# A change to a kernel

A Trainium2 kernel in raw Bass. Each change is traced through the code before it is run; then its result is given, and at the end why.

## The inputs

From the reference program:

~~~python
D_MODEL = 1024
BATCH = 1
SEQ = 512
DEPTH = 1
HEAD_DIM = 64
DIL_CONFIGS = ((128, 1), (512, 4), (2048, 16))
N_DIL_GROUPS = 3
DIL_HEADS = 4
DIL_WIDTH = DIL_HEADS * HEAD_DIM
MOBA_HEADS = 8
MOBA_WIDTH = MOBA_HEADS * HEAD_DIM
MOBA_BLOCK = 256
MOBA_TOPK = 3
MOBA_QCHUNK = 16
RMS_EPS = 1e-6
NEG_INF = -1e30
SPLIT_SIZES = (N_DIL_GROUPS * 3 * DIL_WIDTH, DIL_WIDTH, 3 * MOBA_WIDTH, MOBA_WIDTH, D_MODEL, D_MODEL)
IN_COLS = N_DIL_GROUPS * 3 * DIL_WIDTH + DIL_WIDTH + 4 * MOBA_WIDTH + 2 * D_MODEL
kernel_name = 'hybrid_dilated_moba_gated'
_drawn_inputs = setup_inputs
def setup_inputs(seed: int = 0) -> dict:
    key = jax.random.key(seed)
    ks = jax.random.split(key, 8)
    x = jax.random.normal(ks[0], (BATCH, SEQ, D_MODEL), jnp.float32)
    norm_g = 1.0 + 0.05 * jax.random.normal(ks[1], (DEPTH, D_MODEL), jnp.float32)
    w_in = jax.random.normal(ks[2], (DEPTH, D_MODEL, IN_COLS), jnp.float32) * D_MODEL ** -0.5
    b_merge = 0.1 * jax.random.normal(ks[3], (DEPTH, 2 * D_MODEL), jnp.float32)
    w_pa = jax.random.normal(ks[4], (DEPTH, DIL_WIDTH, D_MODEL), jnp.float32) * DIL_WIDTH ** -0.5
    w_pb = jax.random.normal(ks[5], (DEPTH, MOBA_WIDTH, D_MODEL), jnp.float32) * MOBA_WIDTH ** -0.5
    w_out = jax.random.normal(ks[6], (DEPTH, D_MODEL, D_MODEL), jnp.float32) * D_MODEL ** -0.5
    final_g = 1.0 + 0.05 * jax.random.normal(ks[7], (D_MODEL,), jnp.float32)
    return {'x': x, 'norm_g': norm_g, 'w_in': w_in, 'b_merge': b_merge,
            'w_pa': w_pa, 'w_pb': w_pb, 'w_out': w_out, 'final_g': final_g}
def setup_inputs(seed=0):
    import zlib
    import numpy as np
    out = dict(_drawn_inputs(seed))
    spreads = {}
    factors = {'norm_g': 3.942, 'b_merge': 8.0}
    for name, (base, spread) in spreads.items():
        noise = np.random.default_rng([zlib.crc32(name.encode()), seed]).standard_normal(out[name].shape)
        drawn = base * np.exp(spread * noise) if base else spread * noise
        out[name] = jnp.asarray(drawn.astype(out[name].dtype))
    for name, factor in factors.items():
        out[name] = (out[name] * factor).astype(out[name].dtype)
    return out
~~~

## The kernel

This version passes the check below. Parts that the changes do not touch are left out, as marked.

~~~python
from contextlib import ExitStack
import concourse.bass as bass
from concourse import mybir
import numpy as np
F32 = mybir.dt.float32
F32R = mybir.dt.float32r
I32 = mybir.dt.int32
ALU = mybir.AluOpType
ACT = mybir.ActivationFunctionType
AX = mybir.AxisListType
P = 128
SEQ = 512
D = 1024
TT = SEQ // P
KT_D = D // P
HD = 64
HU = 4
# ... lines 18 to 32 left out
C_RB = C_RA + D
# ... lines 34 to 44 left out
ND = D // P
# ... lines 46 to 87 left out
HALVED = 2
# ... lines 89 to 159 left out
HEADS = []
# ... lines 161 to 193 left out
def hybrid_layer_program(nc, x, norm_g, w_in, b_merge, w_pa, w_pb, w_out, final_g, out):
# ... lines 195 to 197 left out
    with top:
        def sb(name, shape, dt, stack=top):
            return stack.enter_context(nc.sbuf_tensor(name, shape, dt))
        def sem(name):
            return top.enter_context(nc.semaphore(name))
# ... lines 203 to 228 left out
        rstd = sb("rstd", [P, 2 * TT], F32)
# ... lines 230 to 233 left out
        fg = sb("fg", [P, D], F32)
# ... lines 235 to 238 left out
        xs = sb("xs", [P, TT, D], F32, xstack)
        squares = sb("squares", [P, TT, D], F32, xstack)
# ... lines 241 to 254 left out
        o_lows = sb("o_lows", [HD, SEQ], F32, astack)
        o_full = sb("o_full", [P, 4, SEQ], F32, astack)
        zf = sb("zf", [P, 6, SEQ], F32, astack)
        dil_T = sb("dil_T", [P, 2, SEQ], F32, astack)
        stats = sb("stats", [P, TT, NDIL * 8], F32, astack)
        stats3 = sb("stats3", [P, NDIL * TT, NDIL, 8], F32, astack)
        gmin = sb("gmin", [P, NDIL * TT, HU], F32, astack)
        gdif = sb("gdif", [P, NDIL * TT, NDIL, HU], F32, astack)
        gexp = sb("gexp", [P, NDIL * TT, NDIL, HU], F32, astack)
        gsum = sb("gsum", [P, NDIL * TT, NDIL, HU], F32, astack)
        gtot = sb("gtot", [P, NDIL * TT, HU], F32, astack)
        grec = sb("grec", [P, NDIL * TT, HU], F32, astack)
        coef = sb("coef", [P, NDIL * TT, HU], F32, astack)
        fmin = sb("fmin", [P, 2 * HU, TT], F32, astack)
        fsum = sb("fsum", [P, 2 * HU, TT], F32, astack)
        frec = sb("frec", [P, 2 * HU, TT], F32, astack)
        V_rows = sb("V_rows", [P, TT, UW], F32, astack)
        astack.close()
        hstack.close()
        wo_mid = sb("wo_mid", [P, 4, 2, D], F32R)
        with ExitStack() as stack:
            gate_first = sb("gate_first", [P, 4, SEQ], F32, stack)
        merged_first = sb("merged_first", [P, 4, SEQ], F32R)
        first_copy = sb("first_copy", [P, 256], F32)
        u_two = sb("u_two", [P, 256], F32)
        sstack = ExitStack()
        folded = sb("folded", [P, 4, 2, 4, 256], F32R, sstack)
        sstack.close()
        wo_last = sb("wo_last", [P, 2, 2, D], F32R)
        res = sb("res", [P, 2, D], F32)
        weighted = sb("weighted", [P, 2, D], F32)
        with ExitStack() as stack:
            gates = sb("gates", [P, 2 * NSEV, SEQ], F32, stack)
        merged_rest = sb("merged_rest", [P, 2 * NSEV, SEQ], F32R)
        u_three = sb("u_three", [P, 256], F32)
        unused = sb("unused", [P, 1280], F32)
        wo_first = sb("wo_first", [P, 2, 2, D], F32R)
        ps = top.enter_context(nc.psum_tensor("ps", [P, 8, 512], F32))
        def ybank(d):
            return TB if d == ND - 1 else SB
        SB, TB, PVB, MB = 2, 4, 6, 7
        TURN_BANKS = [TB, TB + 1, MB]
        OUT_BANKS = [6, 7, 0, 1, 2, 3, 4, 5, 6]
        PRODUCT_BANKS = [0, 1, PVB, MB]
        FOLDED = {1: 1, 2: 0, 3: 2, 6: 3}
        SUM_AT = {1: 2, 2: 1, 3: 3, 5: 4}
        x_in = [sem(f"x_in{i}") for i in range(TT)]
        vec_in = sem("vec_in")
        fg_in = sem("fg_in")
        raw_in = [sem(f"raw_in{i}") for i in range(NRAW)]
        first_half_in = [sem(f"first_half_in{i}") for i in range(2)]
        const_step = sem("const_step")
        consts_ready = sem("consts_ready")
        squared = sem("squared")
        act_chain = sem("act_chain")
        dve_chain = sem("dve_chain")
        var_ready = sem("var_ready")
        rstd_ready = sem("rstd_ready")
        x_scaled = sem("x_scaled")
        x_scaled_low = sem("x_scaled_low")
        first_hi = sem("first_hi")
        first_lo = sem("first_lo")
        vecs_turned = sem("vecs_turned")
        gb_ready = sem("gb_ready")
        x_turned = sem("x_turned")
        hT_hi_ready = sem("hT_hi_ready")
        hT_lo_ready = sem("hT_lo_ready")
        hi_ready = sem("hi_ready")
        lo_ready = sem("lo_ready")
        sum_ready = sem("sum_ready")
        lo_by_vector = sem("lo_by_vector")
        folds_out = sem("folds_out")
        folds_in = [sem(f"folds_in{i}") for i in range(4)]
        folded_full = [sem(f"folded_full{i}") for i in range(4)]
        folded_hi = [sem(f"folded_hi{i}") for i in range(4)]
        folded_lo = [sem(f"folded_lo{i}") for i in range(4)]
        consumed = sem("consumed")
        first_copied = sem("first_copied")
        u_two_ready = sem("u_two_ready")
        u_three_ready = sem("u_three_ready")
        c11_ready = sem("c11_ready")
        u_four_ready = sem("u_four_ready")
        c12_ready = sem("c12_ready")
        c21_ready = sem("c21_ready")
        c22_ready = sem("c22_ready")
        gate_ready = sem("gate_ready")
        taken = [first_copied, u_two_ready, c22_ready, u_three_ready, c11_ready, c21_ready, c12_ready]
        projected = sem("projected")
        proj_taken = [sem(f"proj_taken{b}") for b in range(2)]
        split_hi = sem("split_hi")
        k_low = sem("k_low")
        stacked = sem("stacked")
        k_copied = [sem(f"k_copied{j}") for j in range(2)]
        z_tanh = sem("z_tanh")
        misc_ready = sem("misc_ready")
        misc_taken = sem("misc_taken")
        scored = sem("scored")
        masked = sem("masked")
        min_ready = sem("min_ready")
        exp_ready = sem("exp_ready")
        turned = sem("turned")
        turn_taken = [sem(f"turn_taken{b}") for b in range(3)]
        valued = sem("valued")
        v_split_hi = sem("v_split_hi")
        turned_hi = sem("turned_hi")
        frec_ready = sem("frec_ready")
        normed = sem("normed")
        o_lows_ready = sem("o_lows_ready")
        values_taken = sem("values_taken")
        v_rows_ready = sem("v_rows_ready")
        v_placed = sem("v_placed")
        moba_gated = sem("moba_gated")
        stats_out = sem("stats_out")
        stats_in = sem("stats_in")
        gdif_ready = sem("gdif_ready")
        gexp_ready = sem("gexp_ready")
        coef_ready = sem("coef_ready")
        o_scaled = sem("o_scaled")
        dil_gated = sem("dil_gated")
        gated_hi = sem("gated_hi")
# ... lines 375 to 452 left out
        def raw_out(k):
            return raw[:, LOAD_OF[("out", k // 2)] % NRAW, D * (k % 2):D * (k % 2) + D]
# ... lines 455 to 481 left out
        def before_in_place(n):
            last = HEADS[HU * (n // 6 - 1) + 2 * (n % 2) + 1]
            return last.s0 + len(last.fills)
# ... lines 485 to 498 left out
        def _(sp):
            for i in range(TT):
                sp.dma_start(xs[:, i, :], x_t[:, i, :]).then_inc(x_in[i], 16)
# ... lines 502 to 555 left out
                    sp.wait_ge(folds_out, 64)
                    sp.wait_ge(scored, _s)
                    for m in (1, 0, 2):
                        load_fold(m)
                if (k, c) == ("r", 0):
                    sp.wait_ge(valued, NH)
                    load_fold(3)
            sp.wait_ge(masked, _s)
            sp.dma_start(fg[:, :], final_g.partition_broadcast(P)).then_inc(fg_in, 16)
            sp.wait_ge(consumed, R_DONE)
            for i in range(2):
                sp.dma_start(res[:, i, :], x_t[:, i, :]).then_inc(res_in[i], 16)
            for i in range(TT):
                for e, g in ((0, groups_of(i)[0]), (1, groups_of(i)[-1])):
                    half = slice(512 * e, 512 * e + 512)
                    sp.wait_ge(out_done, g + 1)
                    sp.dma_start(out_t[:, i, half], weighted[:, i % 2, half]).then_inc(stored[i % 2], 16)
                if i + 2 < TT:
                    sp.wait_ge(res_squared, groups_of(i)[-1] + 1)
                    sp.wait_ge(weighed, groups_of(i)[-1] + 1)
                    sp.dma_start(res[:, i % 2, :], x_t[:, i + 2, :]).then_inc(res_in[i % 2], 16)
            for b in range(2):
                sp.wait_ge(stored[b], 16 * TT)
        @block.gpsimd
        def _(pool):
            steps = [0]
            def link(ins):
                ins.then_inc(const_step, 1)
                steps[0] += 1
                pool.wait_ge(const_step, steps[0])
            link(nc.gpsimd.memset(ident[:], 0.0))
            nc.gpsimd.affine_select(out=ident[:], in_=ident[:], compare_op=ALU.not_equal, fill=1.0, base=0,
                                    pattern=[[-1, P]], channel_multiplier=1).then_inc(consts_ready, 1)
            pool.wait_ge(consts_ready, 1)
            def lows(n):
                pool.wait_ge(hi_ready, n + 1)
                s, count = raw_waits(("w", n // 2), n % 2)
                pool.wait_ge(s, count)
                if n >= NRING:
                    pool.wait_ge(projected, n - 2)
                src, kt = raw_half(n)
                nc.gpsimd.tensor_tensor(ring(w_lo, n, kt), src, ring(w_hi, n, kt).bitcast(F32),
                                        ALU.subtract).then_inc(lo_ready, 1)
            link(nc.gpsimd.iota(d_full[:], [[-1, 512]], base=384, channel_multiplier=1,
                                allow_small_or_imprecise_dtypes=True))
            link(nc.gpsimd.affine_select(out=d_full[:], in_=d_full[:], compare_op=ALU.is_ge, fill=BIG, base=384,
                                         pattern=[[-1, 512]], channel_multiplier=1))
            band = d_band[:].rearrange("p (a c) -> p a c", a=2)
            link(nc.gpsimd.iota(band, [[0, 2], [-1, 256]], base=P, channel_multiplier=1,
                                allow_small_or_imprecise_dtypes=True))
            link(nc.gpsimd.affine_select(out=band, in_=band, compare_op=ALU.is_ge, fill=BIG, base=P,
                                         pattern=[[0, 2], [-1, 256]], channel_multiplier=1))
            link(nc.gpsimd.affine_select(out=band, in_=band, compare_op=ALU.is_ge, fill=BIG, base=0,
                                         pattern=[[0, 2], [1, 256]], channel_multiplier=-1))
            link(nc.gpsimd.iota(d_quad[:], [[-4, P]], base=0, channel_multiplier=4,
                                allow_small_or_imprecise_dtypes=True))
            link(nc.gpsimd.affine_select(out=d_quad[:], in_=d_quad[:], compare_op=ALU.is_ge, fill=BIG, base=0,
# ... lines 613 to 618 stand in the diff
            pool.wait_ge(first_half_in[0], 16)
            nc.gpsimd.tensor_copy(hi[:, low_k, :], src[:, low_k, :]).then_inc(first_hi, 1)
            nc.gpsimd.tensor_copy(hi[:, high_k, :], src[:, high_k, :]).then_inc(hi_ready, 1)
            pool.wait_ge(hi_ready, 1)
            nc.gpsimd.tensor_tensor(lo[:, high_k, :], src[:, high_k, :], hi[:, high_k, :].bitcast(F32),
                                    ALU.subtract).then_inc(lo_ready, 1)
            pool.wait_ge(first_half_in[1], 16)
            src, kt = raw_half(1)
            nc.gpsimd.tensor_copy(ring(w_hi, 1, kt), src).then_inc(hi_ready, 1)
            def normalise(h):
                pool.wait_ge(frec_ready, h.n - NDIL * HU + 1)
                for i, (at, n) in enumerate(h.rows):
                    row = probs[:, h.n % 2, at:at + n]
                    nc.gpsimd.tensor_tensor(row, row, frec[:, h.n - NDIL * HU, i:i + 1].broadcast_to([P, n]),
                                            ALU.mult).then_inc(normed, 1)
            def scale_group(g):
                pool.wait_ge(values_taken, HU * (g + 1))
                pool.wait_ge(coef_ready, NDIL)
                o = o_dil[:, g, :, :].rearrange("p t (h c) -> p (t h) c", c=HD)
                c = coef[:, TT * g:TT * g + TT, :].rearrange("p t h -> p (t h)")
                nc.gpsimd.tensor_tensor(o, o, c.unsqueeze(2).broadcast_to([P, TT * HU, HD]),
                                        ALU.mult).then_inc(o_scaled, 1)
            def add_residue_groups():
                quad, hexa = (o_dil[:, g, :, :].rearrange("p t c -> p (t c)") for g in (QUAD, HEX))
                pool.wait_ge(o_scaled, NDIL)
                nc.gpsimd.tensor_tensor(quad, quad, hexa, ALU.add).then_inc(o_scaled, 1)
            def split_low(item):
                pool.wait_ge(hi_ready, split_count(item))
                if item[0] == "wo":
                    k = item[1]
                    nc.gpsimd.tensor_tensor(wo("lo", k), raw_out(k), wo("hi", k).bitcast(F32),
                                            ALU.subtract).then_inc(lo_ready, 1)
                    return
                o = OP_OF[item]
                slot_free_wait(pool, o)
                nc.gpsimd.tensor_tensor(slot_of(w_lo, o), op_source(item), slot_of(w_hi, o).bitcast(F32),
                                        ALU.subtract).then_inc(lo_ready, 1)
            for n in range(1, NS):
                if n - 2 in TURNS and HEADS[TURNS[n - 2]].kind == FULL:
                    normalise(HEADS[TURNS[n - 2]])
                lows(n)
                for g in range(NDIL):
                    if n - 2 == SCALED[g]:
                        scale_group(g)
                if n - 2 == SCALED[HEX]:
                    add_residue_groups()
            for item in SPLITS:
                if item not in VLOWS:
                    split_low(item)
        @block.tensor
        def _(pe):
            pe.wait_ge(consts_ready, 1)
            for _ in range(WARM):
                pe.matmul(ps[:, 0, 0:P], ident[:, :], ident[:, :], start=True, stop=True)
            for i in range(TT):
                if i < HALVED:
                    pe.wait_ge(x_scaled, i + 1)
                else:
                    pe.wait_ge(x_scaled_low, i - HALVED + 1)
                for k in range(KT_D):
                    if i >= HALVED and k == KT_D // 2:
                        pe.wait_ge(x_scaled, i + 1)
                    if i == 1 and k == 7:
                        pe.wait_ge(gb_ready, 1)
                    last = pe.transpose(ps[:, k, P * i:P * i + P], xs[:, i, P * k:P * k + P], ident[:, :])
                    if i == TT - 1:
                        last.then_inc(x_turned, 1)
                if i == 0:
                    pe.wait_ge(vec_in, 32)
                    pe.transpose(ps[:, 7, SEQ - 24:SEQ], vecs[:, :], ident[0:24, 0:24]).then_inc(vecs_turned, 1)
            def weights_wait(n):
                pe.wait_ge(hi_ready, n + 1)
                pe.wait_ge(lo_ready, n + 1)
            def term(out, k, kts, wh, wl, hh, hl, hh_count=0):
                if hh_count:
                    pe.wait_ge(hT_hi_ready, hh_count)
                pe.matmul(out, wh, hh, start=(k == 0), stop=False)
                pe.matmul(out, wl, hh, start=False, stop=False)
                if hh_count:
                    pe.wait_ge(hT_lo_ready, hh_count)
                return pe.matmul(out, wh, hl, start=False, stop=(k == kts - 1))
            def step_pieces(n):
                kind = step_kind(n)
                def start():
                    if n == 0:
                        pe.wait_ge(first_hi, 1)
                        pe.wait_ge(first_lo, 1)
                    else:
                        weights_wait(n)
                    if kind == "v":
                        weights_wait(n // 2 * 2 + 1)
                    if last_user(n) is not None:
                        proj_taken_wait(pe, last_user(n))
                def column_tile(k):
                    if n == 1 and k == 0:
                        pe.wait_ge(hT_lo_ready, 2)
                    if n == 0 and k == 0:
                        pe.wait_ge(hT_lo_ready, 1)
                    if n == 0 and k == FIRST_K:
                        weights_wait(0)
                    last = term(ps[:, pbank(n), :], k, KT_D, ring(w_hi, n, KT_D)[:, k, :],
                                ring(w_lo, n, KT_D)[:, k, :], hT_hi[:, k, :], hT_lo[:, k, :],
                                hh_count=k + 1 if n == 0 else 0)
                    if k == KT_D - 1:
                        last.then_inc(projected, 1)
                def value_rows(i, ks):
                    t = 2 * (n % 2) + i
                    for k in ks:
                        hh, hl = (h[:, k, P * t:P * t + P] for h in (hT_hi, hT_lo))
                        wh, wl = (pair_ring(w, n)[:, :, P * k:P * k + P] for w in (w_hi, w_lo))
                        o = ps[:, pbank(n), UW * i:UW * i + UW].rearrange("p (j c) -> p j c", j=2)
                        pe.matmul(o, hh, wh, start=(k == 0), stop=False)
                        pe.matmul(o, hl, wh, start=False, stop=False)
                        last = pe.matmul(o, hh, wl, start=False, stop=(k == KT_D - 1))
                    if i == 1 and ks[-1] == KT_D - 1:
                        last.then_inc(projected, 1)
                if kind == "v":
                    pieces = [lambda i=i, k=k: value_rows(i, [k, k + 1]) for i in range(2) for k in range(0, KT_D, 2)]
                else:
# ... lines 738 to 742 left out
            def turn_misc(m, c, g):
# ... lines 744 to 749 left out
                for t in range(TT):
                    last = pe.transpose(ps[:, MB, P * t:P * t + P], o_dil[:, g, t, P * c:P * c + P], ident[:, :])
                last.then_inc(misc_ready, 1)
            def scores(h, f):
# ... lines 754 to 760 left out
                for i, at, k0, nk in h.fills[f][2]:
                    rows = slice(P * i, P * i + P)
                    if h.kind in RESIDUE:
                        last = pe.matmul(bank[:, at:at + 2 * nk].rearrange("p (a c) -> p a c", a=2),
                                         QTs[:, h.local, rows], KTs[:, h.local, :, k0:k0 + nk],
                                         start=True, stop=True)
                    else:
                        nk = max(nk, 256)
                        for part in range(2):
                            last = pe.matmul(bank[:, at:at + nk], QTs[:, h.local, rows],
                                             KTs[:, h.local, part, k0:k0 + nk], start=(part == 0), stop=(part == 1))
                last.then_inc(scored, 1)
            def turns(h, f):
# ... lines 774 to 780 left out
                for b, (i, _, at) in enumerate(h.blocks[4 * f:4 * f + 4]):
# ... lines 782 to 785 left out
                    last = pe.transpose(ps[:, TURN_BANKS[bank], P * b:P * b + P],
                                        probs[:, h.n % 2, at:at + P], ident[:, :])
                last.then_inc(turned, 1)
            def values(h):
# ... lines 790 to 798 left out
                if h.kind == FULL:
                    for kt, (at, n) in enumerate(T_KEYS):
                        for t in (pT_hi, pT_lo):
                            last = pe.matmul(ps[:, PVB, SEQ - n:SEQ],
# ... lines 803 to 805 left out
                    last.then_inc(valued, 1)
                    return
                V = V_odd if h.unit % 2 else V_even
                for i in range(TT):
                    mine = [(b, kt) for b, (q, kt, _) in enumerate(h.blocks) if q == i]
                    for b, kt in mine:
                        last = pe.matmul(ps[:, PVB, HD * i:HD * i + HD], probsT[:, P * b:P * b + P],
                                         V[:, kt, HD * h.local:HD * h.local + HD],
                                         start=((b, kt) == mine[0]), stop=((b, kt) == mine[-1]))
                last.then_inc(valued, 1)
# ... lines 816 to 839 left out
            def product(o):
# ... lines 841 to 863 left out
                for k in range(4):
                    pe.matmul(out, wh[:, k, :], hh[:, k, :], start=(k == 0), stop=False)
                    pe.matmul(out, wh[:, k, :], hl[:, k, :], start=False, stop=False)
                    last = pe.matmul(out, wl[:, k, :], hh[:, k, :], start=False, stop=(k == 3))
                last.then_inc(consumed, 1)
            def branches(o):
# ... lines 870 to 883 left out
                for e in range(3):
                    k = 3 * half + e
                    b = k >= 2
                    last = term(ps[:, ybank(d) + b, :], k - 2 * b, 4 if b else 2, wh[:, e, :], wl[:, e, :],
                                gat_hi[:, k, :], gat_lo[:, k, :])
                last.then_inc(consumed, 1)
            for o, op in enumerate(OPS):
                (product if op[0] == "r" else branches)(o)
            for i in range(TT):
# ... lines 893 to 904 left out
                for k, g in order:
# ... lines 906 to 914 left out
                    pe.matmul(o, mh, wo("hi", k)[:, cols], start=(k == 0), stop=False)
                    pe.matmul(o, mh, wo("lo", k)[:, cols], start=False, stop=False)
                    last = pe.matmul(o, ml, wo("hi", k)[:, cols], start=False, stop=(k == KT_D - 1))
                    if k == KT_D - 1:
                        last.then_inc(out_ready, 1)
        @block.scalar
        def _(act):
            def highs(n):
                s, count = raw_waits(("w", n // 2), n % 2)
                act.wait_ge(s, count)
                if n == 2:
                    act.wait_ge(hi_ready, 2)
                if n >= NRING:
                    act.wait_ge(projected, n - 2)
                src, kt = raw_half(n)
                nc.scalar.copy(ring(w_hi, n, kt), src).then_inc(hi_ready, 1)
            def split_high(item):
                s, count = raw_waits(("out", item[1] // 2) if item[0] == "wo" else
                                     item[:2])
                act.wait_ge(s, count)
                if item[0] == "wo":
                    k = item[1]
                    if k < 2:
                        act.wait_ge(gated_lo, 6)
                        act.wait_ge(valued, NH)
                    else:
                        act.wait_ge(consumed, R_DONE)
                    nc.scalar.copy(wo("hi", k), raw_out(k)).then_inc(hi_ready, 1)
                    return
                if item[0] == "r" and item[2] in SUM_AT:
                    act.wait_ge(sum_ready, 4 * item[1] + SUM_AT[item[2]])
                o = OP_OF[item]
                slot_free_wait(act, o)
                nc.scalar.copy(slot_of(w_hi, o), op_source(item)).then_inc(hi_ready, 1)
            def fold_high(n):
                act.wait_ge(folded_full[n], 2 if n % 2 else 3)
                nc.scalar.copy(folded_early[:, n, 0, :, :], fold_full(n)).then_inc(folded_hi[n], 1)
            def prepare(o):
                for item in SPLITS:
                    if DUE[item] == o:
                        split_high(item)
            act.dma_start(vecs[0:8, :], norm_g.rearrange("l (k p) -> (l k) p", p=P)).then_inc(vec_in, 16)
            act.dma_start(vecs[8:24, :], b_merge.rearrange("l (k p) -> (l k) p", p=P)).then_inc(vec_in, 16)
            act.wait_ge(consts_ready, 1)
            nc.scalar.activation(unread[:], ident[:, 0:1], ACT.Sqrt)
            def square_rows(i, n):
                act.wait_ge(x_in[i], 16)
                nc.scalar.activation(squares[:, i, 0:n], xs[:, i, 0:n], ACT.Square,
                                     accum_out=ss[:, i:i + 1]).then_inc(squared, 1)
            def root(i):
                act.wait_ge(var_ready, i + 1)
                nc.scalar.activation(rstd[:, i:i + 1], rvar[:, i:i + 1], ACT.Sqrt).then_inc(rstd_ready, 1)
            def scale_low_half(i):
                act.wait_ge(rstd_ready, i + 1)
                half = xs[:, i, 0:D // 2]
                nc.scalar.activation(half, half, ACT.Copy, scale=rstd[:, i:i + 1]).then_inc(x_scaled_low, 1)
            for i in range(HALVED):
# ... lines 972 to 982 stand in the diff
                nc.scalar.activation(hT_hi[:, k, :], ps[:, k, :], ACT.Copy,
                                     scale=gb[:, k:k + 1]).then_inc(hT_hi_ready, 1)
            def take_step(n):
                kind = step_kind(n)
                u, j = n // 6, n % 2
                src = ps[:, pbank(n), :]
                if kind in ("k", "q", "v"):
                    act.wait_ge(projected, n + 1)
                    if kind in "kq" and u:
                        act.wait_ge(scored, before_in_place(n))
                    if kind in "kq":
                        for e in range(2):
                            same, _ = halves(e)
                            dst = KTs[same, 2 * j + e, 0, :] if kind == "k" else QTs[same, 2 * j + e, :]
                            nc.scalar.activation(residue_major(UNITS[u], dst), residue_order(UNITS[u], src[same, :]),
                                                 ACT.Copy,
                                                 scale=HD ** -0.5 if kind == "q" else 1.0).then_inc(split_hi, 1)
                    else:
                        if UNITS[u] == FULL:
                            act.wait_ge(valued, HU * (u - 1))
                            nc.scalar.copy(split_values(u)[:, 2 * j:2 * j + 2, :, 0, :],
                                           src.rearrange("p (t h c) -> p t h c", t=2, h=HU)).then_inc(v_split_hi, 1)
                        elif UNITS[u] == BAND:
                            V = V_odd if u % 2 else V_even
                            nc.scalar.copy(V[:, 2 * j:2 * j + 2, :].rearrange("p t c -> p (t c)"),
                                           src).then_inc(proj_taken[pbank(n)], 1)
                        else:
                            act.wait_ge(v_placed, 16 * TT * (u - 1))
                            nc.scalar.copy(V_rows[:, 2 * j:2 * j + 2, :].rearrange("p t c -> p (t c)"),
                                           src).then_inc(v_rows_ready, 1)
                elif kind == "z":
                    act.wait_ge(projected, n + 1)
                    nc.scalar.activation(zf[:, n - NZ0, :], src, ACT.Tanh, scale=0.5).then_inc(z_tanh, 1)
                elif kind in ("ra", "rb"):
                    act.wait_ge(projected, n + 1)
                    b = kind == "rb"
                    act.wait_ge(turned, _t)
                    nc.scalar.activation(gate(b, 0, j), src, ACT.Tanh, scale=0.5,
                                         bias=hbias[:, 8 * b + j:8 * b + j + 1]).then_inc(proj_taken[pbank(n)], 1)
            def take_turns(h):
                for f in range(h.tfills):
                    if h.kind == FULL:
                        act.wait_ge(turned, h.t0 + f + 1)
                        act.wait_ge(valued, h.n)
                        act.wait_ge(folds_out, 64)
                        n = P * len(h.blocks[4 * f:4 * f + 4])
                        src, dst = ps[:, TURN_BANKS[f], 0:n], turned_columns(pT_hi, f)
                        if f == 2:
                            src = src.rearrange("p (a c) -> p a c", a=2)
                        nc.scalar.copy(dst, src).then_inc(turned_hi, 1)
                    elif (h.t0 + f) % 2 == 0:
                        act.wait_ge(turned, h.t0 + f + 1)
                        if h.n:
                            act.wait_ge(valued, h.n)
                        n = P * len(h.blocks[4 * f:4 * f + 4])
                        nc.scalar.copy(probsT[:, 512 * f:512 * f + n],
                                       ps[:, TB, 0:n]).then_inc(turn_taken[0], 1)
# ... lines 1040 to 1096 left out
                    _, w, c = GATED[n]
                    if n == 0:
                        act.wait_ge(misc_ready, len(MISC))
                    if w == "a":
                        act.wait_ge(dil_gated, c + 1)
                    else:
                        act.wait_ge(moba_gated, c + 1)
                    t = c if w == "a" else 2 + c
                    nc.scalar.copy(gat_hi[:, t, :], zf[:, t, :]).then_inc(gated_hi, 1)
                lows_due = s in VALUES and HEADS[VALUES[s]].kind == FULL
                if s in SCORES:
                    exps(HEADS[SCORES[s]], lambda: lows_due and take_o_lows(HEADS[VALUES[s]]))
                elif lows_due:
                    take_o_lows(HEADS[VALUES[s]])
                if s in TURNS:
                    take_turns(HEADS[TURNS[s]])
                if s == COEF - 1:
                    load_stats()
            take_step(NS - 1)
            for o in range(len(OPS) + 3):
                if o and o - 1 < len(OPS) and OPS[o - 1][0] == "r":
                    take_product(o - 1)
                if o > 1 and o - 2 < len(OPS) and OPS[o - 2][0] == "r" and OPS[o - 2][2] in (5, 6):
                    squash(OPS[o - 2][1], OPS[o - 2][2] - 5)
                if o > 2 and OPS[o - 3][0] == "y" and OPS[o - 3][2] == 1:
                    merged_high(OPS[o - 3][1])
                prepare(o)
            for i in range(TT):
                for g in groups_of(i):
                    _, at, n = GROUPS[g]
                    act.wait_ge(res_added, g + 1)
                    nc.scalar.activation(ps[:, OUT_BANKS[g], 0:n], res[:, i % 2, at:at + n],
                                         ACT.Square, accum_out=out_ss[:, g:g + 1]).then_inc(res_squared, 1)
                act.wait_ge(out_mean, groups_of(i)[-1] - i)
                act.wait_ge(res_squared, groups_of(i)[-1] + 1)
                nc.scalar.activation(rms[:, i:i + 1], out_ss[:, g:g + 1], ACT.Sqrt, scale=1.0 / D,
                                     bias=mean[:, g - 1:g]).then_inc(out_rms, 1)
        @block.vector
        def _(dve):
            chain = [0]
            def link(ins):
                ins.then_inc(dve_chain, 1)
                chain[0] += 1
                dve.wait_ge(dve_chain, chain[0])
            def scale_rows(i, at):
                dve.wait_ge(rstd_ready, i + 1)
                nc.vector.tensor_scalar(xs[:, i, at:], xs[:, i, at:], rstd[:, i:i + 1], None,
                                        ALU.mult).then_inc(x_scaled, 1)
            def variance(i):
                dve.wait_ge(squared, i + 1)
                link(nc.vector.tensor_scalar(var[:, i:i + 1], ss[:, i:i + 1], 1.0 / D, EPS, ALU.mult, ALU.add))
                nc.vector.reciprocal(rvar[:, i:i + 1], var[:, i:i + 1]).then_inc(var_ready, 1)
            def turn_vectors():
                dve.wait_ge(vecs_turned, 1)
                link(nc.vector.tensor_copy(gb[:], ps[:, 7, SEQ - 24:SEQ]))
                nc.vector.tensor_scalar(hbias[:], gb[:, 8:24], 0.5, None, ALU.mult).then_inc(gb_ready, 1)
            for i in range(HALVED):
                variance(i)
# ... lines 1155 to 1160 stand in the diff
                                                accum_out=ss_part[:, 0:1]))
# ... lines 1162 to 1175 stand in the diff
                                    ring(w_hi, 0, kt)[:, 0:FIRST_K, :].bitcast(F32),
                                    ALU.subtract).then_inc(first_lo, 1)
            for k in range(KT_D):
                dve.wait_ge(hT_hi_ready, k + 1)
                nc.vector.scalar_tensor_tensor(out=hT_lo[:, k, :], in0=ps[:, k, :], scalar=gb[:, k:k + 1],
                                               in1=hT_hi[:, k, :].bitcast(F32), op0=ALU.mult,
                                               op1=ALU.subtract).then_inc(hT_lo_ready, 1)
            def stack_parts(n):
                unit = UNITS[n // 6]
                for e in range(2):
                    same, other = halves(e)
                    src = residue_order(unit, ps[same, pbank(n), :])
                    dve.wait_ge(split_hi, stacks_before(n) + e + 1)
                    if step_kind(n) == "q":
                        hi, lo = (residue_major(unit, QTs[rows, 2 * (n % 2) + e, :]) for rows in (same, other))
                        nc.vector.scalar_tensor_tensor(out=lo, in0=src, scalar=HD ** -0.5,
                                                       in1=hi.bitcast(F32), op0=ALU.mult,
                                                       op1=ALU.subtract).then_inc(stacked, 1)
                    else:
                        hi, lo = (residue_major(unit, KTs[same, 2 * (n % 2) + e, part, :]) for part in range(2))
                        nc.vector.tensor_tensor(lo, src, hi.bitcast(F32), ALU.subtract).then_inc(k_low, 1)
            def take_step(n):
                kind, u, j = step_kind(n), n // 6, n % 2
                if kind in "kq":
                    stack_parts(n)
                elif kind == "v" and UNITS[u] == FULL:
                    dve.wait_ge(v_split_hi, v_steps_before(n) + 1)
                    hi, lo = (split_values(u)[:, 2 * j:2 * j + 2, :, part, :] for part in range(2))
                    nc.vector.tensor_tensor(lo, ps[:, pbank(n), :].rearrange("p (t h c) -> p t h c", t=2, h=HU),
                                            hi.bitcast(F32), ALU.subtract).then_inc(proj_taken[pbank(n)], 1)
                elif kind == "z":
                    z = zf[:, n - NZ0, :]
                    dve.wait_ge(z_tanh, n - NZ0 + 1)
                    nc.vector.scalar_tensor_tensor(out=z, in0=z, scalar=1.0, in1=ps[:, pbank(n), :],
                                                   op0=ALU.add, op1=ALU.mult).then_inc(proj_taken[pbank(n)], 1)
            def take_misc(m, c, g):
                dve.wait_ge(misc_ready, m + 1)
                src, acc = ps[:, MB, :], dil_T[:, c, :]
                if g == 0:
                    nc.vector.tensor_copy(acc, src).then_inc(misc_taken, 1)
                else:
                    dve.wait_ge(misc_taken, m)
                    acc = residue_order(g, acc)
                    nc.vector.tensor_tensor(acc, residue_major(g, src), acc, ALU.add).then_inc(misc_taken, 1)
            def gate_dilated(c):
                m = [at for _, at in MISC].index((c, NTURN - 1))
                dve.wait_ge(misc_taken, m + 1)
                proj_taken_wait(dve, NZ0 + c)
                nc.vector.tensor_tensor(zf[:, c, :], dil_T[:, c, :], zf[:, c, :], ALU.mult).then_inc(dil_gated, 1)
            def gate_moba(c):
                dve.wait_ge(values_taken, NDIL * HU + 2 * c + 2)
                proj_taken_wait(dve, NZ0 + 2 + c)
                z = zf[:, 2 + c, :]
                nc.vector.tensor_tensor(z, o_full[:, c, :], z, ALU.mult).then_inc(moba_gated, 1)
            def recips(h):
                n = h.n - NDIL * HU
                dve.wait_ge(exp_ready, TT * (h.n + 1))
                nc.vector.reciprocal(frec[:, n, :], fsum[:, n, :]).then_inc(frec_ready, 1)
# ... lines 1234 to 1257 left out
            def mask_fill(h, f):
                lo, hi, _ = h.fills[f]
                dve.wait_ge(scored, h.s0 + f + 1)
                if h.n >= 2 and f == 0:
                    last = HEADS[h.n - 2]
                    dve.wait_ge(turned, last.t0 + last.tfills)
                at = pfill(h.kind, f)
                dst = probs[:, h.n % 2, at + lo:at + hi]
                if h.kind in RESIDUE:
# ... lines 1267 to 1269 left out
                    link(nc.vector.scalar_tensor_tensor(out=dst, in0=dist, scalar=SLOPE[h.n], in1=parts[:, 0, :, :],
                                                        op0=ALU.mult, op1=ALU.subtract))
# ... lines 1272 to 1278 left out
                nc.vector.scalar_tensor_tensor(out=dst, in0=dist, scalar=SLOPE[h.n], in1=src, op0=ALU.mult,
# ... lines 1280 to 1315 left out
            def coef_end():
                dve.wait_ge(gexp_ready, 1)
                link(nc.vector.tensor_tensor(gsum[:], gexp[:], stats3[:, :, :, HU:2 * HU], ALU.mult))
# ... lines 1319 to 1321 left out
                for g in range(NDIL):
                    r = slice(TT * g, TT * g + TT)
                    nc.vector.tensor_tensor(coef[:, r, :], gexp[:, r, g, :], grec[:, r, :],
                                            ALU.mult).then_inc(coef_ready, 1)
            def merge(d):
# ... lines 1327 to 1335 left out
                link(nc.vector.scalar_tensor_tensor(out=y, in0=ga, scalar=1.0, in1=y, op0=ALU.add, op1=ALU.mult))
                link(nc.vector.scalar_tensor_tensor(out=gb_, in0=gb_, scalar=1.0, in1=ps[:, ybank(d) + 1, :],
                                                    op0=ALU.add, op1=ALU.mult))
# ... lines 1339 to 1451 left out
            link(nc.vector.tensor_scalar(d_hex[:], apart, 1.0, BIG, ALU.min, ALU.mult))
            link(nc.vector.tensor_tensor(d_hex[:], d_hex[:], d_quad[:], ALU.max))
            for s in range(NS):
# ... lines 1455 to 1481 left out
                if s == ZERO_SLOT:
                    dve.wait_ge(folds_out, 64)
                    for t in (pT_hi, pT_lo):
                        link(nc.vector.tensor_scalar(t[:, T_ZERO:T_ZERO + P], ident[:], 0.0, None, ALU.mult))
# ... lines 1486 to 1498 left out
            for i in range(TT):
                dve.wait_ge(res_in[i % 2], 16 * (i // 2 + 1))
                groups = groups_of(i)
                for g in groups:
# ... lines 1503 to 1505 left out
                    nc.vector.scalar_tensor_tensor(out=part, in0=ps[:, OUT_BANKS[g], 0:n], scalar=0.25,
                                                   in1=part, op0=ALU.mult, op1=ALU.add).then_inc(res_added, 1)
# ... lines 1508 to 1510 left out
                    nc.vector.tensor_tensor(weighted[:, i % 2, cols], part, fg[:, cols],
                                            ALU.mult).then_inc(weighed, 1)
                    if g != groups[-1]:
                        dve.wait_ge(res_squared, g + 1)
                        if g == groups[0]:
                            nc.vector.tensor_scalar(mean[:, g:g + 1], out_ss[:, g:g + 1], 1.0 / D, EPS,
                                                    ALU.mult, ALU.add).then_inc(out_mean, 1)
                        else:
                            dve.wait_ge(out_mean, g - i)
                            nc.vector.scalar_tensor_tensor(out=mean[:, g:g + 1], in0=out_ss[:, g:g + 1],
                                                           scalar=1.0 / D, in1=mean[:, g - 1:g], op0=ALU.mult,
                                                           op1=ALU.add).then_inc(out_mean, 1)
                dve.wait_ge(out_rms, i + 1)
                link(nc.vector.reciprocal(rstd[:, TT + i:TT + i + 1], rms[:, i:i + 1]))
                dve.wait_ge(weighed, groups[-1] + 1)
                for g in groups:
                    _, at, n = GROUPS[g]
                    cols = weighted[:, i % 2, at:at + n]
                    nc.vector.tensor_scalar(cols, cols, rstd[:, TT + i:TT + i + 1], None,
                                            ALU.mult).then_inc(out_done, 1)
_INS = ["x", "norm_g", "w_in", "b_merge", "w_pa", "w_pb", "w_out", "final_g"]
_FLAT = {"w_in", "w_pa", "w_pb", "w_out"}
def kernel(**inputs):
# ... lines 1534 to 1543 left out
    out = nc.dram_tensor("out_0", (1, SEQ, D), F32, kind="ExternalOutput").ap()
# ... lines 1545 to 1547 left out
~~~

## The check

Each version is built for the chip and then run in the instruction-level simulator with its race detector on. The run must end, and the outputs must be finite and agree with the reference within bounds. A version can fail by a data race, a semaphore race, a deadlock, NaN or inf, wrong values, a read of memory that it has not written, or a refusal by the build. The simulator fills memory that was never written with NaN and refuses most reads of bytes that still belong to an earlier tile. The race detector takes semaphore waits and drains, with what follows from them, as order. Queue order serves between TensorE's matmuls and transposes, except in the row-tile case below; on another engine it does not order a compute instruction's write after an earlier compute instruction's read, whatever the distance. It also counts as data races, when nothing orders them, two engines on one PSUM bank and 32-partition quadrant, reads included; two matmuls from different row tiles of one tiling mode into one bank and quadrant; and two Pool instructions in which different Q7 cores both read or both write the same 16 partitions, the cores being counted from each operand's start partition. A wait on an engine's compute instruction covers its earlier compute instructions. Most reads of SBUF or PSUM bytes last written under another tensor's name are refused, padding included.

## Change 1, to the kernel above

~~~diff
--- before.py
+++ after.py
@@ -613,6 +613,9 @@
                                          pattern=[[-1, P]], channel_multiplier=1))
             nc.gpsimd.iota(d_hex[:].bitcast(I32), [[-1, P]], base=0, channel_multiplier=1).then_inc(consts_ready, 1)
             pool.wait_ge(consts_ready, 2)
+            pool.wait_ge(rstd_ready, HALVED + 1)
+            third = xs[:, HALVED, 0:D // 2]
+            nc.gpsimd.tensor_scalar(third, third, rstd[:, HALVED:HALVED + 1], None, ALU.mult).then_inc(x_scaled_low, 1)
             src, kt = raw_half(0)
             hi, lo = ring(w_hi, 0, kt), ring(w_lo, 0, kt)
             low_k, high_k = slice(0, FIRST_K), slice(FIRST_K, KT_D)
@@ -972,11 +975,10 @@
                 square_rows(i, D)
                 root(i)
             square_rows(2, D)
+            root(2)
             square_rows(3, D // 2)
-            for i in range(HALVED, TT):
-                root(i)
-            for i in range(HALVED, TT):
-                scale_low_half(i)
+            root(3)
+            scale_low_half(3)
             act.wait_ge(gb_ready, 1)
             for k in range(KT_D):
                 act.wait_ge(x_turned, k + 1)
@@ -1155,6 +1157,7 @@
                 scale_rows(i, 0)
             turn_vectors()
             last, high = TT - 1, slice(D // 2, D)
+            variance(last - 1)
             dve.wait_ge(x_in[last], 16)
             link(nc.vector.scalar_tensor_tensor(out=squares[:, last, high], in0=xs[:, last, high], scalar=1.0,
                                                 in1=xs[:, last, high], op0=ALU.mult, op1=ALU.mult,
@@ -1162,14 +1165,13 @@
             nc.vector.tensor_scalar(ss_part[:, 1:2], ss_part[:, 0:1], 1.0 / D, EPS, ALU.mult,
                                     ALU.add).then_inc(dve_chain, 1)
             chain[0] += 1
-            variance(last - 1)
+            scale_rows(last - 1, D // 2)
             dve.wait_ge(dve_chain, chain[0])
             dve.wait_ge(squared, last + 1)
             link(nc.vector.scalar_tensor_tensor(out=var[:, last:TT], in0=ss[:, last:TT], scalar=1.0 / D,
                                                 in1=ss_part[:, 1:2], op0=ALU.mult, op1=ALU.add))
             nc.vector.reciprocal(rvar[:, last:TT], var[:, last:TT]).then_inc(var_ready, 1)
-            for i in range(HALVED, TT):
-                scale_rows(i, D // 2)
+            scale_rows(last, D // 2)
             dve.wait_ge(first_hi, 1)
             src, kt = raw_half(0)
             nc.vector.tensor_tensor(ring(w_lo, 0, kt)[:, 0:FIRST_K, :], src[:, 0:FIRST_K, :],
~~~

### Trace

1. The diff, hunk by hunk.
 - Pool, after `pool.wait_ge(consts_ready, 2)`: a new wait `rstd_ready >= HALVED + 1` (3). A new in-place `tensor_scalar` on `xs[:, 2, 0:512]`, with scalar `rstd[:, 2:3]`, increments `x_scaled_low`.
 - Scalar: `root(2)` moves ahead of `square_rows(3, D // 2)`, `root(3)` follows it, and `scale_low_half(2)` is removed. Only `scale_low_half(3)` stays, and it also increments `x_scaled_low`.
 - Vector: `variance(2)` moves ahead of the sum of squares over `xs[:, 3, 512:1024]`.
 - Vector: `scale_rows(2, D // 2)` takes the old place of `variance`, and only `scale_rows(3, D // 2)` comes at the end. `x_scaled`, `var_ready` and `dve_chain` are touched.

2. Operands of the Pool instruction. `third` is `[128, 512]` fp32 in SBUF and starts at partition 0. `rstd[:, 2:3]` is a `[128, 1]` fp32 SBUF operand. Nothing is in PSUM. Both names are existing tensors, so there is no space change. Each Q7 core works on its own 16 partitions, and the neighbouring `iota` writes `d_hex`, another tensor with the same start partition. No illegality shows.

3. Are the inputs of that instruction ready? `rstd_ready` is incremented only by `root(0)`, `root(1)`, `root(2)`, `root(3)`, in that order on the Scalar engine. Value 3 therefore means `root(2)` has completed and `rstd[:, 2:3]` is written. The Scalar engine's `square_rows(2, D)` reads `xs[:, 2, :]` before `root(2)`. `root(2)` needs `var_ready >= 3`, and `variance(2)` needs `squared >= 3`, so that read has ended. `square_rows(2, D)` itself waited on `x_in[2]`, so the load is covered too. The Pool write cannot meet an earlier reader of these bytes.

4. Does the reordering deadlock?
 - Scalar: `square_rows(2, D)` brings `squared` to 3, then `root(2)` waits `var_ready >= 3`.
 - Vector: after `turn_vectors()`, `variance(2)` waits `squared >= 3` and gives `var_ready` 3. `turn_vectors` waits on `vecs_turned`, which TensorE issues after tile 0 and `vec_in`; neither needs row 2.
 - Scalar: `root(2)` gives `rstd_ready` 3, then `square_rows(3, D // 2)` gives `squared` 4.
 - Vector: `scale_rows(2, 512)` waits `rstd_ready >= 3`, which is met. Then `squared >= 4` is met and `var_ready` becomes 4.
 - Scalar: `root(3)` and `scale_low_half(3)` follow. Pool waits only for 3. No cycle appears.

5. Vector chain counts. `variance(2)` calls `link` once, and that closes with its own wait. The sum of squares is another `link`. Then comes `ss_part[:, 1:2]` with `.then_inc(dve_chain, 1)` and `chain[0] += 1`. `scale_rows` does not touch the chain. `dve.wait_ge(dve_chain, chain[0])` then waits for exactly the `ss_part` write before `var[:, 3:4]` reads it. The count is right, and one engine makes all the increments.

6. `x_scaled`. Vector increments it for rows 0, 1, 2, 3 in that order, as TensorE's `pe.wait_ge(x_scaled, i + 1)` expects. The high halves `xs[:, 2, 512:]` and `xs[:, 3, 512:]` are written by Vector, disjoint from Pool's 0:512. The sum of squares over row 3's high half and its later in-place scaling are separated by its `link`. This part holds.

7. `x_scaled_low`. TensorE runs:
 - i = 2: `pe.wait_ge(x_scaled_low, i - HALVED + 1)`, so value 1, then transposes of `xs[:, 2, 128k:128k+128]` for k = 0 to 3.
 - i = 3: value 2, then the same for row 3.
 Before the change both increments came from the Scalar engine, row 2 first, so value 1 named row 2. Now row 2's increment comes from Pool and row 3's from Scalar. Can Scalar's come first?

8. Scalar's route to its increment: `square_rows(3, 512)`, then `root(3)` on `var_ready >= 4`, then `act.wait_ge(rstd_ready, 4)`. `var_ready` 4 comes from Vector, whose preceding waits are on `rstd_ready`, `x_in[3]`, `squared` and `dve_chain`. None of these follows from the Pool instruction: Pool's only signal from it is `x_scaled_low` itself. Pool's route is its stack of `iota` and `affine_select` links, `consts_ready`, then `rstd_ready >= 3`. After `root(2)` the two branches run freely, and nothing orders one increment after the other.

9. Consequence at i = 2. Value 1 can be met by Scalar's increment for row 3 while Pool is still writing row 2. The wait is one that different increments can meet. Should Scalar win, TensorE transposes `xs[:, 2, 0:512]` partly unscaled, beside Pool's write. Does another wait protect the read? The next one in that trip is `x_scaled >= 3` at k = 4, which comes after the low-half reads and covers Vector's high half only. No printed line closes it.

10. At i = 3 the wait for 2 needs both increments, so row 3 and everything after `x_turned` is ordered, including later reuse of the `xs` bytes. The fault is confined to the wait for 1.

11. `first_hi`, `hi_ready` and `lo_ready` on Pool come later than before, but their order is unchanged. TensorE needs them only at step 0, after the transposes, so the delay only costs time.

12. Weighing. Operands, chain counts and progress hold. The fault is the shared `x_scaled_low`, now raised by two unordered engines and awaited at the intermediate value 1. That ambiguity exists on every schedule, whichever engine happens to arrive first. The data race on `xs[:, 2, 0:512]` is its consequence, and wrong values need the unlucky timing. The forecast is a report of a semaphore race at TensorE's wait for value 1, with a data race on row 2 as the next most likely form.

Verdict before the run: it fails with a semaphore race (chance of passing: 4 in 100).

### Result

The version failed with a semaphore race.

~~~text
SemaphoreRace: PE (I-686) waits for semaphore $119 x_scaled_low >= 1, which can be met by Pool (I-317) (incremented it to 1) and also by Activation (I-4013) (incremented it to 2): on hardware the wait may pass after either.
~~~

## Trying a fix

Steps 7 to 9 found it. The wait is TensorE's `x_scaled_low >= 1` at i = 2; I-317 is the Pool scaling of row 2, I-4013 Scalar's `scale_low_half(3)`. Each row needs its own semaphore; a Scalar wait on Pool would also order them, but ties row 3 to row 2.

~~~diff
--- before.py
+++ after.py
@@ -313,4 +313,5 @@
         x_scaled = sem("x_scaled")
         x_scaled_low = sem("x_scaled_low")
+        third_scaled = sem("third_scaled")
         first_hi = sem("first_hi")
         first_lo = sem("first_lo")
@@ -616,5 +617,5 @@
             pool.wait_ge(rstd_ready, HALVED + 1)
             third = xs[:, HALVED, 0:D // 2]
-            nc.gpsimd.tensor_scalar(third, third, rstd[:, HALVED:HALVED + 1], None, ALU.mult).then_inc(x_scaled_low, 1)
+            nc.gpsimd.tensor_scalar(third, third, rstd[:, HALVED:HALVED + 1], None, ALU.mult).then_inc(third_scaled, 1)
             src, kt = raw_half(0)
             hi, lo = ring(w_hi, 0, kt), ring(w_lo, 0, kt)
@@ -678,5 +679,5 @@
                     pe.wait_ge(x_scaled, i + 1)
                 else:
-                    pe.wait_ge(x_scaled_low, i - HALVED + 1)
+                    pe.wait_ge(third_scaled if i == HALVED else x_scaled_low, 1)
                 for k in range(KT_D):
                     if i >= HALVED and k == KT_D // 2:
~~~

Pool alone raises `third_scaled` and Scalar alone raises `x_scaled_low`, each once, so each TensorE wait for 1 has one possible source. TensorE still passes both before the last transposes, which keeps later reuse of `xs` ordered. The added semaphore stays below the 256 on the core, of which some are reserved, if the left-out lines hold few. A left-out user of `x_scaled_low` at 2 would now hang, but none is likely. The Pool instruction's other orderings hold by steps 3 and 6. Chance of passing: 93 in 100.

The patched version passed the check.

The run confirms that the patched version meets the check; it was not run on a chip. The patch cures the fault: each wait has one source, Pool and Scalar still scale their rows side by side, and no part of the change is given up but one more semaphore is spent. The forecast's remarks on left-out lines, about semaphores and users of `x_scaled_low`, were guesses; the pass shows no hang. The printed lines show no other place to mend.

## Why change 1 failed

A wait for at least a count names no producer. An increment that it does not count, but that could stand in for a counted one, is safe only when it is ordered after the wait or after the increments that are counted. The race detector applies this rule. Before the change Scalar alone raised `x_scaled_low`, row 2 then row 3, so 1 meant row 2.

On a chip TensorE could pass the wait on row 3's increment and transpose row 2's low half before Pool has scaled all of it. The Trainium skill's architecture page says that engines run in parallel and synchronise only through semaphores.

The trace in hindsight. Steps 7 to 9 decided it.

Step 8 is incomplete where it says "whose preceding waits are on `rstd_ready`, `x_in[3]`, `squared` and `dve_chain`": `turn_vectors()` also waits on `vecs_turned`. That comes from TensorE's tile 0 trip and does not depend on the Pool scaling, so the finding stands.

Step 11 is too narrow where it says "TensorE needs them only at step 0": `weights_wait(n)` waits on `hi_ready` and `lo_ready` at later steps too, and Vector waits on `first_hi`. None of these waits stands before the transposes of `xs`, so its finding also stands.

The counts recount correctly: `rstd_ready` 3 for row 2, `var_ready` 4 for row 3, k = 0 to 3 for the low half. The pass of the patched version supports steps 2 to 6, since it keeps the same Pool operands, order of roots and Vector chain. The data race named in step 12 would follow from the same wait, and the patched version passes without one.

To carry over. When one of several increments of a semaphore moves to another engine, check each wait that does not count them all. An increment left uncounted that could stand in for a counted one must be ordered after the wait or after the increments that are counted. Where it is neither, add such an order or give the moved increment its own semaphore.
